# A change to a kernel

A Trainium2 kernel in Tile. Each change is traced through the code before it is run; then its result is given, and at the end why.

## The inputs

From the reference program:

~~~python
D_MODEL = 2048
BATCH = 1
SEQ = 256
DEPTH = 1
HEAD_DIM = 64
ATTN_HEADS = D_MODEL // 128
KV_HEADS = ATTN_HEADS // 4
Q_DIM = ATTN_HEADS * HEAD_DIM
KV_DIM = KV_HEADS * HEAD_DIM
WINDOW = 128
ATTN_BLOCK = 128
ROPE_THETA = 10000.0
D_INNER = D_MODEL
SSM_HEAD_DIM = 64
SSM_HEADS = D_INNER // SSM_HEAD_DIM
SSM_GROUPS = 4
D_STATE = 128
CONV_WIDTH = 4
CHUNK = 128
CONV_DIM = D_INNER + 2 * SSM_GROUPS * D_STATE
FFN_HIDDEN = -(-(8 * D_MODEL) // (3 * 256)) * 256
PLE_DIM = 256
IN_DIM = Q_DIM + 2 * KV_DIM + D_INNER + CONV_DIM + SSM_HEADS + 2 * D_MODEL
NORM_EPS = 1e-6
SSM_NORM_EPS = 1e-5
kernel_name = "hybrid_swa_sink_ssd_gated_block"
_drawn_inputs = setup_inputs
def setup_inputs(seed: int = 0) -> dict:
    key = jax.random.key(seed)
    ks = jax.random.split(key, 24)
    L = DEPTH
    ones_noise = lambda k, shape: 1.0 + 0.05 * jax.random.normal(k, shape, jnp.float32)
    dt0 = jnp.exp(jax.random.uniform(ks[5], (L, SSM_HEADS), jnp.float32, np.log(1e-3), np.log(1e-1)))
    return {
        "x": jax.random.normal(ks[0], (BATCH, SEQ, D_MODEL), jnp.float32),
        "p": jax.random.normal(ks[1], (DEPTH, BATCH, SEQ, PLE_DIM), jnp.float32),
        "positions": jnp.tile(jnp.arange(SEQ, dtype=jnp.int32)[None], (BATCH, 1)),
        "g_mix": ones_noise(ks[2], (L, D_MODEL)),
        "w_in": _dense(ks[3], (L, D_MODEL, IN_DIM), D_MODEL),
        "conv_w": _dense(ks[4], (L, CONV_WIDTH, CONV_DIM), CONV_WIDTH),
        "conv_b": 0.02 * jax.random.normal(ks[6], (L, CONV_DIM), jnp.float32),
        "dt_bias": dt0 + jnp.log(-jnp.expm1(-dt0)),
        "a_log": jnp.log(jax.random.uniform(ks[7], (L, SSM_HEADS), jnp.float32, 1.0, 16.0)),
        "d_skip": ones_noise(ks[8], (L, SSM_HEADS)),
        "g_ssd": ones_noise(ks[9], (L, D_INNER)),
        "sinks": 0.5 * jax.random.normal(ks[10], (L, ATTN_HEADS), jnp.float32),
        "w_attn_br": _dense(ks[11], (L, Q_DIM, D_MODEL), Q_DIM),
        "w_ssd_br": _dense(ks[12], (L, D_INNER, D_MODEL), D_INNER),
        "w_o": _dense(ks[13], (L, D_MODEL, D_MODEL), D_MODEL),
        "g_ffn": ones_noise(ks[14], (L, D_MODEL)),
        "w_gate": _dense(ks[15], (L, D_MODEL, FFN_HIDDEN), D_MODEL),
        "w_up": _dense(ks[16], (L, D_MODEL, FFN_HIDDEN), D_MODEL),
        "w_down": _dense(ks[17], (L, FFN_HIDDEN, D_MODEL), FFN_HIDDEN),
        "g_ple": ones_noise(ks[18], (L, D_MODEL)),
        "w_ple_gate": _dense(ks[19], (L, D_MODEL, D_MODEL), D_MODEL),
        "w_ple_proj": _dense(ks[20], (L, PLE_DIM, D_MODEL), PLE_DIM),
        "g_final": ones_noise(ks[21], (D_MODEL,)),
    }
def setup_inputs(seed=0):
    import zlib
    import numpy as np
    out = dict(_drawn_inputs(seed))
    spreads = {}
    factors = {'conv_b': 3.901, 'd_skip': 3.717, 'sinks': 8.0, 'g_ple': 7.485}
    for name, (base, spread) in spreads.items():
        noise = np.random.default_rng([zlib.crc32(name.encode()), seed]).standard_normal(out[name].shape)
        drawn = base * np.exp(spread * noise) if base else spread * noise
        out[name] = __import__('jax').numpy.asarray(drawn.astype(out[name].dtype))
    for name, factor in factors.items():
        out[name] = (out[name] * factor).astype(out[name].dtype)
    return out
~~~

## The kernel

This version passes the check below. Parts that the changes do not touch are left out, as marked.

~~~python
from collections import deque
from contextlib import ExitStack
import numpy as np
import concourse.bass as bass
import concourse.tile as tile
from concourse import mybir
from concourse._compat import with_exitstack
from concourse.masks import make_identity
F32 = mybir.dt.float32
F32R = mybir.dt.float32r
I32 = mybir.dt.int32
AF = mybir.ActivationFunctionType
ALU = mybir.AluOpType
AX = mybir.AxisListType
P = 128
D = 2048
SEQ = 256
NT = SEQ // P
KD = D // P
NB = 512
HD = 64
NH = 16
NKV = 4
SSM_H = 32
GROUPS = 4
HPG = SSM_H // GROUPS
FFN = 5632
PLE = 256
QO, KO, ZO, XO, BO, CO, DTO, GAO, GSO = 0, 1024, 1536, 3584, 5632, 6144, 6656, 6688, 8736
V_GMIX, V_GSSD, V_GFFN, V_GPLE, V_CW, V_CB = 0, 16, 32, 48, 64, 160
NVEC = 184
R_DTB, R_ALOG, R_DSK, R_SINK = 0, 32, 64, 96
NROW = 112
WARM = 7
EPS = 1e-6
SSM_EPS = 1e-5
NEG = -1.0e30
ROPE_THETA = 10000.0
RND = 12582912.0
RND_MID = RND * 2.0 ** 9
RND_HIGH = RND * 2.0 ** 18
def _two_pi_parts():
    parts, rest = [], 2.0 * np.pi
    for _ in range(3):
        e = np.floor(np.log2(rest))
        q = 2.0 ** (e - 11)
        c = np.floor(rest / q) * q
        parts.append(float(c))
        rest -= c
    parts.append(float(np.float32(rest)))
    return parts
@with_exitstack
def block_kernel(ctx: ExitStack, tc: tile.TileContext, x, x_t, p_t, positions, vecs, rows, g_final,
# ... lines 54 to 56 left out
    const = ctx.enter_context(tc.tile_pool(name="const", bufs=1))
    big_p = ctx.enter_context(tc.tile_pool(name="big", bufs=17))
    wraw_p = ctx.enter_context(tc.tile_pool(name="wraw", bufs=4))
    whi_p = ctx.enter_context(tc.tile_pool(name="whi", bufs=4))
    wlo_p = ctx.enter_context(tc.tile_pool(name="wlo", bufs=3))
    roll_p = ctx.enter_context(tc.tile_pool(name="roll", bufs=5))
    stat_p = ctx.enter_context(tc.tile_pool(name="stat", bufs=4))
    acc_p = ctx.enter_context(tc.tile_pool(name="acc", bufs=4, space=bass.MemoryType.PSUM))
    aux_p = ctx.enter_context(tc.tile_pool(name="aux", bufs=4, space=bass.MemoryType.PSUM))
    def big(shape, dtype=F32, name="big"):
        return big_p.tile(shape, dtype, name=name, tag="big")
    def roll(name="roll"):
        return roll_p.tile([P, NB], F32, name=name, tag="roll")
    def acc_tile():
        return acc_p.tile([P, NB], F32, name="acc", tag="acc")
    def aux_tile():
        return aux_p.tile([P, NB], F32, name="aux", tag="aux")
    side, heads = deque(), deque()
    def pump(n):
        for _ in range(n):
            for q in (side, heads):
                if q:
                    q.popleft()()
    def drain(*queues):
        for q in queues or (side,):
            while q:
                q.popleft()()
    def idle():
        pass
    ident = const.tile([P, P], F32, name="ident")
    make_identity(nc, ident)
    vec = const.tile([P, NVEC], F32, name="vec")
    row = const.tile([P, NROW], F32, name="row")
    def vcol(base, i):
        return vec[:, base + i:base + i + 1]
    def bcast_mid(ap, n):
        a, b = ap.shape
        return ap.unsqueeze(1).broadcast_to([a, n, b])
    def bcast_last(ap, n):
        a, b = ap.shape
        return ap.unsqueeze(2).broadcast_to([a, b, n])
    def split_to(dst, j0, ps, gains=None):
        if gains is None:
            nc.scalar.copy(out=dst[:, 0, j0:j0 + 2, :], in_=ps)
            nc.vector.tensor_tensor(out=dst[:, 1, j0:j0 + 2, :], in0=ps,
                                    in1=dst[:, 0, j0:j0 + 2, :].bitcast(F32), op=ALU.subtract)
        else:
            for j in range(2):
                nc.scalar.activation(out=dst[:, 0, j0 + j, :], in_=ps[:, j, :], func=AF.Copy,
                                     scale=gains[j])
                nc.vector.scalar_tensor_tensor(out=dst[:, 1, j0 + j, :], in0=ps[:, j, :],
                                               scalar=gains[j],
                                               in1=dst[:, 0, j0 + j, :].bitcast(F32),
                                               op0=ALU.mult, op1=ALU.subtract)
    def transpose_pair(src, col0, dst, j0, gains=None):
        ps = aux_tile().rearrange("p (j t) -> p j t", j=2)
        for j in range(2):
            for t in range(NT):
                c = col0 + j * P
                nc.tensor.transpose(out=ps[:, j, t * P:(t + 1) * P], in_=src[t][:, c:c + P],
                                    identity=ident)
        split_to(dst, j0, ps, gains)
    def feat_tiles(n, name):
        return [big([P, 2, 4, SEQ], F32R, name=name) for _ in range(n)]
    def stat(tiles, k):
        return tiles[k // 4][:, 0, k % 4, :], tiles[k // 4][:, 1, k % 4, :]
    def mean_parts(n, eps, name):
        m = const.tile([P, NT, n + 1], F32, name=name)
        nc.vector.memset(m[:, :, n:n + 1], eps)
        return m
    mhalf = const.tile([P, NT], F32, name="mhalf")
    nc.gpsimd.memset(mhalf, -0.5)
    def rsqrt_mean(parts, out_r):
        n = out_r.shape[1]
        s = stat_p.tile([P, NT], F32, name="rms_s")[:, :n]
        nc.vector.tensor_reduce(out=s, in_=parts, op=ALU.add, axis=AX.X)
        nc.gpsimd.tensor_tensor(out=out_r, in0=s, in1=mhalf[:, :n], op=ALU.pow)
    def nblock(w, col0, lhs, nk, subs=((0, NB),), pumps=1, before=None, kc=2):
        width = sum(s[1] for s in subs)
        accs = [[acc_tile() for _ in range(NT)] for _ in subs]
        for c in range(nk // kc):
            if before is not None:
                before(c)
            wr = wraw_p.tile([P, kc, width], F32, name="wr", tag="wr")
            nc.sync.dma_start(
                out=wr, in_=w[c * kc * P:(c + 1) * kc * P, col0:col0 + width].rearrange(
                    "(k p) n -> p k n", p=P))
            wh = whi_p.tile([P, kc, width], F32R, name="wh", tag="wh")
            if c == 0 and before is load_u:
                nc.vector.tensor_copy(out=wh, in_=wr)
            else:
                nc.scalar.copy(out=wh, in_=wr)
            wl = wlo_p.tile([P, kc, width], F32R, name="wl", tag="wl")
            nc.vector.tensor_tensor(out=wl, in0=wr, in1=wh.bitcast(F32), op=ALU.subtract)
            for kk in range(kc):
                for si, (s0, sn) in enumerate(subs):
                    for t in range(NT):
                        k = kc * c + kk
                        hi, lo = lhs(k)
                        o = accs[si][t][:, :sn]
                        ts = slice(t * P, (t + 1) * P)
                        cs = slice(s0, s0 + sn)
                        nc.tensor.matmul(o, hi[:, ts], wh[:, kk, cs], start=(k == 0), stop=False)
                        nc.tensor.matmul(o, hi[:, ts], wl[:, kk, cs], start=False, stop=False)
                        nc.tensor.matmul(o, lo[:, ts], wh[:, kk, cs], start=False,
                                         stop=(k == nk - 1))
            pump(pumps)
        return accs
    warm = roll("warm")
    nc.vector.memset(warm, 0.0)
    wps = aux_tile()
    for _ in range(WARM):
        nc.tensor.matmul(wps[:, 0:P], warm[:, 0:P], warm[:, P:2 * P], start=True, stop=True)
    nc.scalar.dma_start(out=vec, in_=vecs)
    warm_act = stat_p.tile([P, 2], F32, name="warm_act")
    nc.gpsimd.memset(warm_act, 0.0)
    nc.scalar.copy(out=warm_act, in_=warm_act)
    xT = [big([P, 8, SEQ], F32, name="xT") for _ in range(2)]
    sq = big([P, 2, 2, SEQ], F32, name="sq")
    ones = const.tile([P, 2], F32, name="ones")
    nc.vector.memset(ones, 1.0)
    pos_i = const.tile([P, NT], I32, name="pos_i")
    upper = const.tile([P, P], F32, name="upper")
    nc.gpsimd.memset(upper, 1.0)
    nc.gpsimd.affine_select(out=upper, in_=upper, compare_op=ALU.is_ge, fill=0.0, base=0,
                            pattern=[[1, P]], channel_multiplier=-1)
    below = const.tile([P, P], F32, name="below")
    nc.gpsimd.memset(below, 1.0)
    nc.gpsimd.affine_select(out=below, in_=below, compare_op=ALU.is_ge, fill=0.0, base=-1,
                            pattern=[[-1, P]], channel_multiplier=1)
    below_r = const.tile([P, P], F32R, name="below_r")
    nc.vector.tensor_copy(out=below_r, in_=below)
    amask = const.tile([P, 2 * P], F32, name="amask")
    nc.gpsimd.memset(amask, 0.0)
    nc.gpsimd.affine_select(out=amask, in_=amask, compare_op=ALU.is_ge, fill=NEG, base=-1,
                            pattern=[[1, 2 * P]], channel_multiplier=-1)
    nc.gpsimd.affine_select(out=amask, in_=amask, compare_op=ALU.is_ge, fill=NEG, base=P,
                            pattern=[[-1, 2 * P]], channel_multiplier=1)
    invf = const.tile([P, HD // 2], F32, name="invf")
    for i in range(HD // 2):
        f = float(np.float32(ROPE_THETA) ** np.float32(-i * 2.0 / HD))
        nc.gpsimd.memset(invf[:, i:i + 1], f)
    uT = feat_tiles(4, "uT")
    r1 = const.tile([P, NT], F32, name="r1")
    ssq1 = mean_parts(1, EPS, "ssq1")
    def pair_of(i):
        ks = slice(2 * i % 8, 2 * i % 8 + 2)
        return xT[i // 4][:, ks, :]
    def split_x(i):
        nc.sync.dma_start(out=pair_of(i), in_=x_t[:, 2 * i:2 * i + 2, :])
        split_to(uT[i // 2], 2 * (i % 2), pair_of(i), [vcol(V_GMIX, 2 * i + j) for j in range(2)])
    def square_x(i):
        nc.scalar.activation(out=sq[:, min(i, 1)], in_=pair_of(i), func=AF.Square,
                             scale=D ** -0.5)
        if i > 0:
            nc.gpsimd.tensor_tensor(out=sq[:, 0], in0=sq[:, 0], in1=sq[:, 1], op=ALU.add)
    split_at = {0: 0, 1: 1, 3: 2, 5: 3, 7: 4, 9: 5, 10: 6, 11: 7}
    square_at = {2: 0, 4: 1, 6: 2, 8: 3, 10: 4, 11: 5, 12: 6, 13: 7}
    def load_u(k):
        if k in split_at:
            split_x(split_at[k])
        if k in square_at:
            square_x(square_at[k])
        if k == 13:
            nc.gpsimd.dma_start(out=row, in_=rows.partition_broadcast(P))
            nc.gpsimd.dma_start(out=pos_i, in_=positions)
            nc.gpsimd.tensor_tensor(out=sq[:, 0, 0], in0=sq[:, 0, 0], in1=sq[:, 0, 1], op=ALU.add)
        if k == 14:
            token_sums()
    def token_sums():
        ps = aux_tile()
        for t in range(NT):
            nc.tensor.matmul(ps[:, 2 * t:2 * t + 2], sq[:, 0, 0, t * P:(t + 1) * P], ones,
                             start=True, stop=True)
        nc.vector.tensor_copy(out=ssq1[:, :, 0:1], in_=ps[:, 0:4].rearrange("p (t a) -> p t a", t=NT)[:, :, 0:1])
        rsqrt_mean(ssq1, r1)
    def lhs_u(k):
        return stat(uT, k)
    def evac_rows(ps, width, col0, dst, r):
        for t in range(NT):
            nc.scalar.activation(out=dst[t][:, col0:col0 + width], in_=ps[t][:, :width],
                                 func=AF.Copy, scale=r[:, t:t + 1])
    def conv_pair(src, col0, ctile, acc):
        ps = aux_tile().rearrange("p (j t) -> p j t", j=2)
        for j in range(2):
            for t in range(NT):
                c = col0 + j * P
                nc.tensor.transpose(out=ps[:, j, t * P:(t + 1) * P], in_=src[t][:, c:c + P],
                                    identity=ident)
        for j in range(2):
            def tap(i):
                return vcol(V_CW, i * 24 + ctile + j)
            nc.scalar.activation(out=acc[:, j, :], in_=ps[:, j, :], func=AF.Identity,
                                 scale=tap(3), bias=vcol(V_CB, ctile + j))
            for sh in (1, 2, 3):
                nc.vector.scalar_tensor_tensor(out=acc[:, j, sh:], in0=ps[:, j, :SEQ - sh],
                                               scalar=tap(3 - sh), in1=acc[:, j, sh:],
                                               op0=ALU.mult, op1=ALU.add)
    bcT = big([P, 2, GROUPS, SEQ], F32, name="bcT")
    bc_acc = {}
    brow = const.tile([P, GROUPS, P], F32, name="brow")
    def queue_bc(which, src, nt0=0):
        def pair(i):
            def run():
                if i == 0:
                    bc_acc[which] = big([P, 4, SEQ], F32, name="cacc")
                a = bc_acc[which]
                conv_pair(src, i * 2 * P, 16 + 4 * which + 2 * i, a[:, 2 * i:2 * i + 2, :])
                if i == 1:
                    nc.scalar.activation(out=bcT[:, which], in_=a, func=AF.Silu)
            return run
        side.extend((pair(0), idle, pair(1)) + (idle,) * 8)
        if which == 0:
            def tr():
                ps = aux_tile().rearrange("p (g n) -> p g n", g=GROUPS)
                for g in range(GROUPS):
                    nc.tensor.transpose(out=ps[:, g, :], in_=bcT[:, 0, g, 0:P], identity=ident)
                nc.scalar.copy(out=brow, in_=ps)
            side.append(tr)
    accs = nblock(w_in, BO, lhs_u, KD, pumps=0, before=load_u, kc=1)
    xb = [roll("xb") for _ in range(NT)]
    evac_rows(accs[0], NB, 0, xb, r1)
    queue_bc(0, xb)
    rot = const.tile([P, NT, 2, HD // 2], F32, name="rot")
    def make_rot():
        pos_f = stat_p.tile([P, NT], F32, name="pos_f")
        nc.vector.tensor_copy(out=pos_f, in_=pos_i)
        sgn = stat_p.tile([P, NT], F32, name="pos_sgn")
        nc.vector.tensor_scalar(out=sgn, in0=pos_f, scalar1=0.0, scalar2=2.0, op0=ALU.is_ge,
                                op1=ALU.mult)
        nc.vector.tensor_scalar(out=sgn, in0=sgn, scalar1=-1.0, scalar2=None, op0=ALU.add)
        nc.vector.tensor_tensor(out=pos_f, in0=pos_f, in1=sgn, op=ALU.mult)
        ang = stat_p.tile([P, NT, HD // 2], F32, name="ang")
        nc.vector.tensor_tensor(out=ang, in0=bcast_last(pos_f, HD // 2),
                                in1=bcast_mid(invf, NT), op=ALU.mult)
        k = stat_p.tile([P, NT, HD // 2], F32, name="rot_k")
        kh = stat_p.tile([P, NT, HD // 2], F32, name="rot_kh")
        km = stat_p.tile([P, NT, HD // 2], F32, name="rot_km")
        inv2pi = 1.0 / (2.0 * np.pi)
        c1, c2, c3, c4 = _two_pi_parts()
        def rnd(o, i, m):
            nc.vector.tensor_scalar(out=o, in0=i, scalar1=m, scalar2=None, op0=ALU.add)
            nc.vector.tensor_scalar(out=o, in0=o, scalar1=-m, scalar2=None, op0=ALU.add)
        def less(kk, c):
            nc.vector.scalar_tensor_tensor(out=ang, in0=kk, scalar=-c, in1=ang, op0=ALU.mult,
                                           op1=ALU.add)
        nc.vector.tensor_scalar(out=k, in0=ang, scalar1=inv2pi, scalar2=None, op0=ALU.mult)
        rnd(k, k, RND)
        rnd(kh, k, RND_HIGH)
        nc.vector.tensor_tensor(out=k, in0=k, in1=kh, op=ALU.subtract)
        rnd(km, k, RND_MID)
        nc.vector.tensor_tensor(out=k, in0=k, in1=km, op=ALU.subtract)
        for kk, c in ((kh, c1), (km, c1), (kh, c2), (k, c1), (km, c2), (kh, c3), (k, c2),
                      (km, c3), (kh, c4), (k, c3), (km, c4), (k, c4)):
            less(kk, c)
        nc.vector.tensor_scalar(out=k, in0=ang, scalar1=inv2pi, scalar2=None, op0=ALU.mult)
        rnd(k, k, RND)
        for c in (c1, c2, c3, c4):
            less(k, c)
        nc.vector.tensor_scalar(out=kh, in0=ang, scalar1=float(np.pi / 2), scalar2=None,
                                op0=ALU.add)
        nc.vector.tensor_scalar(out=km, in0=kh, scalar1=float(np.pi), scalar2=-2.0 * np.pi,
                                op0=ALU.is_gt, op1=ALU.mult)
        nc.vector.tensor_tensor(out=kh, in0=kh, in1=km, op=ALU.add)
        lim = 3.1415925
        for a, o in ((kh, 0), (ang, 1)):
            nc.vector.tensor_scalar(out=a, in0=a, scalar1=lim, scalar2=-lim, op0=ALU.min,
                                    op1=ALU.max)
            nc.scalar.activation(out=rot[:, :, o, :], in_=a, func=AF.Sin)
        nc.vector.tensor_tensor(out=sgn, in0=sgn, in1=r1, op=ALU.mult)
        for t in range(NT):
            for o, sc in ((0, r1), (1, sgn)):
                nc.vector.tensor_scalar(out=rot[:, t, o], in0=rot[:, t, o],
                                        scalar1=sc[:, t:t + 1], scalar2=None, op0=ALU.mult)
    side.append(make_rot)
    W2 = (NB + SSM_H) // 2
    accs = nblock(w_in, CO, lhs_u, KD, subs=((0, W2), (W2, W2)), kc=1)
    cb = [roll("cb") for _ in range(NT)]
    dtv = const.tile([P, NT, SSM_H], F32, name="dtv")
    for t in range(NT):
        nc.vector.scalar_tensor_tensor(out=dtv[:, t], in0=accs[1][t][:, W2 - SSM_H:W2],
                                       scalar=r1[:, t:t + 1],
                                       in1=row[:, R_DTB:R_DTB + SSM_H],
                                       op0=ALU.mult, op1=ALU.add)
    evac_rows(accs[0], W2, 0, cb, r1)
    for t in range(NT):
        nc.vector.tensor_scalar(out=cb[t][:, W2:], in0=accs[1][t][:, :NB - W2],
                                scalar1=r1[:, t:t + 1], scalar2=None, op0=ALU.mult)
    dt = const.tile([P, NT, SSM_H], F32, name="dt")
    av = const.tile([P, NT, SSM_H], F32, name="av")
    ahi = const.tile([P, NT, SSM_H], F32R, name="ahi")
    alo = const.tile([P, NT, SSM_H], F32R, name="alo")
    dstate = const.tile([P, SSM_H], F32, name="dstate")
    eacs = const.tile([P, SSM_H], F32, name="eacs")
    def make_dt():
        def t3(name):
            return stat_p.tile([P, NT, SSM_H], F32, name=name, tag="dtmp")
        e = t3("dt_e")
        nc.vector.tensor_scalar(out=e, in0=dtv, scalar1=-1.0, scalar2=None, op0=ALU.mult)
        nc.vector.tensor_tensor(out=e, in0=e, in1=dtv, op=ALU.min)
        nc.scalar.activation(out=e, in_=e, func=AF.Exp)
        s = t3("dt_s")
        nc.vector.tensor_scalar(out=s, in0=e, scalar1=2.0, scalar2=None, op0=ALU.add)
        nc.vector.reciprocal(out=s, in_=s)
        nc.vector.tensor_tensor(out=s, in0=s, in1=e, op=ALU.mult)
        s2 = t3("dt_s2")
        nc.vector.tensor_tensor(out=s2, in0=s, in1=s, op=ALU.mult)
        nc.vector.tensor_scalar(out=e, in0=s2, scalar1=1.0 / 17.0, scalar2=None, op0=ALU.mult)
        for n in (15, 13, 11, 9, 7, 5, 3):
            nc.vector.scalar_tensor_tensor(out=e, in0=e, scalar=1.0 / n, in1=s2, op0=ALU.add,
                                           op1=ALU.mult)
        nc.vector.scalar_tensor_tensor(out=e, in0=e, scalar=1.0, in1=s, op0=ALU.add,
                                       op1=ALU.mult)
        nc.vector.tensor_scalar(out=s, in0=dtv, scalar1=0.0, scalar2=None, op0=ALU.max)
        nc.vector.scalar_tensor_tensor(out=dt, in0=e, scalar=2.0, in1=s, op0=ALU.mult,
                                       op1=ALU.add)
        ea = stat_p.tile([P, SSM_H], F32, name="ea")
        nc.scalar.activation(out=ea, in_=row[:, R_ALOG:R_ALOG + SSM_H], func=AF.Exp)
        nc.vector.scalar_tensor_tensor(out=av, in0=dt, scalar=-1.0, in1=bcast_mid(ea, NT),
                                       op0=ALU.mult, op1=ALU.mult)
        nc.vector.tensor_copy(out=ahi, in_=av)
        nc.vector.tensor_tensor(out=alo, in0=av, in1=ahi.bitcast(F32), op=ALU.subtract)
    def make_decays():
        ps = aux_tile()
        nc.tensor.matmul(ps[:, 0:SSM_H], below, av[:, 0, :], start=True, stop=True)
        nc.tensor.matmul(ps[:, SSM_H:2 * SSM_H], upper, av[:, 1, :], start=True, stop=True)
        nc.scalar.activation(out=dstate, in_=ps[:, 0:SSM_H], func=AF.Exp)
        nc.scalar.activation(out=eacs, in_=ps[:, SSM_H:2 * SSM_H], func=AF.Exp)
    side.extend((make_dt, idle, idle, idle, make_decays))
    queue_bc(1, cb)
    yT = feat_tiles(4, "yT")
    ssq2 = mean_parts(GROUPS, SSM_EPS, "ssq2")
    GW = HPG * HD
    mix = {}
    def hslice(g):
        return slice(g * HPG, (g + 1) * HPG)
    def queue_decay(g):
        builds, products = [], []
        for c in range(NT):
            def build(c=c):
                rr = big([P, 2, HPG, P], F32R, name="dec_in")
                mix[g, c, "rr"] = rr
                for i, a in ((0, ahi), (1, alo)):
                    nc.gpsimd.tensor_tensor(out=rr[:, i], in0=bcast_mid(upper, HPG),
                                            in1=bcast_last(a[:, c, hslice(g)].bitcast(F32), P),
                                            op=ALU.mult)
            def mats(c=c):
                rr = mix.pop((g, c, "rr"))
                if c == 0:
                    mix[g, "m"] = big([P, NT, HPG, P], F32, name="dec")
                m = mix[g, "m"]
                for h in range(2):
                    ps = aux_tile()
                    hs = slice(h * 4, h * 4 + 4)
                    for i in range(2):
                        nc.tensor.matmul(ps, below_r, rr[:, i, hs, :], start=(i == 0),
                                         stop=(i == 1))
                    nc.scalar.activation(out=m[:, c, hs, :], in_=ps, func=AF.Exp)
                cs = slice(c * P, (c + 1) * P)
                ps = aux_tile()
                nc.tensor.matmul(ps[:, :P], bcT[:, 0, g, cs], bcT[:, 1, g, cs], start=True,
                                 stop=True)
                cbm = stat_p.tile([P, P], F32, name="cbm")
                nc.vector.tensor_tensor(out=cbm, in0=ps[:, :P], in1=upper, op=ALU.mult)
                nc.gpsimd.tensor_tensor(out=m[:, c], in0=m[:, c], in1=bcast_mid(cbm, HPG),
                                        op=ALU.mult)
            builds.append(build)
            products.append(mats)
        side.extend((builds[0], idle, builds[1], idle, products[0], idle, products[1]))
    def queue_xs(g, src):
        def conv(i):
            def run():
                if i == 0:
                    mix[g, "xc"] = big([P, 4, SEQ], F32, name="xc")
                xc = mix[g, "xc"]
                conv_pair(src, i * 2 * P, 4 * g + 2 * i, xc[:, 2 * i:2 * i + 2, :])
                if i == 1:
                    nc.scalar.activation(out=xc, in_=xc, func=AF.Silu)
            return run
        def rows_of(t):
            def run():
                xc = mix[g, "xc"]
                if t == 0:
                    mix[g, "xd"] = big([P, NT, 2, GW], F32, name="xd")
                xd = mix[g, "xd"]
                ps = aux_tile()
                for i in range(4):
                    nc.tensor.transpose(out=ps[:, i * P:(i + 1) * P],
                                        in_=xc[:, i, t * P:(t + 1) * P], identity=ident)
                psh = ps.rearrange("p (e d) -> p e d", e=HPG)
# ... lines 447 to 451 left out
                if t == 0:
                    xs = mix[g, "sz"][:, 2]
                    nc.gpsimd.tensor_tensor(
                        out=xs.rearrange("p (e d) -> p e d", e=HPG),
                        in0=xd[:, 0, 0].rearrange("p (e d) -> p e d", e=HPG),
                        in1=bcast_last(dstate[:, hslice(g)], HD), op=ALU.mult)
            return run
        def states():
            ps = aux_tile()
            nc.tensor.matmul(ps, brow[:, g, :], mix[g, "sz"][:, 2], start=True, stop=True)
            nc.scalar.copy(out=mix[g, "sz"][:, 3], in_=ps)
# ... lines 463 to 473 left out
                    nc.tensor.matmul(po, bcT[:, 1, g, P:SEQ], mix[g, "sz"][:, 3], start=True,
                                     stop=True)
# ... lines 476 to 482 left out
        def gate():
            xd, sz = mix[g, "xd"], mix.pop((g, "sz"))
            for t in range(NT):
                nc.gpsimd.tensor_tensor(out=xd[:, t, 1], in0=xd[:, t, 1], in1=sz[:, t],
                                        op=ALU.mult)
                junk = roll("junk")
                nc.scalar.activation(out=junk, in_=xd[:, t, 1], func=AF.Square, scale=D ** -0.5,
                                     accum_out=ssq2[:, t, g:g + 1])
        def flip(i):
            def run():
                xd = mix[g, "xd"]
                transpose_pair([xd[:, t, 1] for t in range(NT)], i * 2 * P, yT[g], 2 * i,
                               [vcol(V_GSSD, 4 * g + 2 * i + j) for j in range(2)])
            return run
# ... lines 497 to 506 left out
    def rope(ps, t, dst):
        pv = ps.rearrange("p (h a d) -> p h a d", h=4, a=2)
        cosb = rot[:, t, 0].unsqueeze(1).unsqueeze(1).broadcast_to([P, 4, 2, HD // 2])
        sinb = bcast_mid(rot[:, t, 1], 4)
        dv = dst.rearrange("p h (a d) -> p h a d", a=2)
        tmp = roll("rtmp")[:, :4 * HD].rearrange("p (h a d) -> p h a d", h=4, a=2)
        nc.vector.tensor_tensor(out=dv, in0=pv, in1=cosb, op=ALU.mult)
        nc.vector.tensor_tensor(out=tmp[:, :, 0], in0=pv[:, :, 1], in1=sinb, op=ALU.mult)
        nc.vector.tensor_tensor(out=tmp[:, :, 1], in0=pv[:, :, 0], in1=sinb, op=ALU.mult)
        nc.gpsimd.tensor_tensor(out=dv[:, :, 0], in0=dv[:, :, 0], in1=tmp[:, :, 0],
                                op=ALU.subtract)
        nc.gpsimd.tensor_tensor(out=dv[:, :, 1], in0=dv[:, :, 1], in1=tmp[:, :, 1], op=ALU.add)
    accs = nblock(w_in, KO, lhs_u, KD)
# ... lines 520 to 530 left out
        accs = nblock(w_in, QO + j * NB, lhs_u, KD)
# ... lines 532 to 537 left out
    def q_flip(i):
        def run():
            ps = aux_tile().rearrange("p (j t) -> p j t", j=2)
            for j in range(2):
                pi = 2 * i + j
                for t in range(NT):
                    nc.tensor.transpose(out=ps[:, j, t * P:(t + 1) * P],
                                        in_=qrot[:, t, 2 * pi:2 * pi + 2, :].rearrange(
                                            "p h d -> p (h d)"), identity=ident)
            nc.scalar.copy(out=qT[:, 2 * i:2 * i + 2, :], in_=ps)
        return run
    def k_flip():
        ps = aux_tile().rearrange("p (j t) -> p j t", j=2)
        for j in range(2):
            for t in range(NT):
                nc.tensor.transpose(out=ps[:, j, t * P:(t + 1) * P],
                                    in_=krot[:, t, 2 * j:2 * j + 2, :].rearrange(
                                        "p h d -> p (h d)"), identity=ident)
        nc.gpsimd.memset(kT, 0.0)
        for j in range(2):
            nc.scalar.copy(out=kT[0:HD, 2 * j, :], in_=ps[0:HD, j, :])
            nc.scalar.copy(out=kT[HD:P, 2 * j + 1, :], in_=ps[HD:P, j, :])
    def queue_heads(g):
        def scores():
            s = big([P, 4, 3 * P], F32, name="sc")
            mix["s", g] = s
            mx = stat_p.tile([P, NT, 4], F32, name="mx")
# ... lines 565 to 570 left out
            nc.vector.scalar_tensor_tensor(out=s[:, :, 0:P], in0=ps, scalar=HD ** -0.5,
                                           in1=bcast_mid(amask[:, P:], 4), op0=ALU.mult,
                                           op1=ALU.add)
            for i in range(2):
                ps = aux_tile().rearrange("p (h k) -> p h k", h=2)
                for h in range(2):
                    pi = (g // 2) * 4 + 2 * i + h
                    nc.tensor.matmul(ps[:, h, :], qT[:, pi, P:SEQ], kT[:, g, :], start=True,
                                     stop=True)
                nc.vector.scalar_tensor_tensor(out=s[:, 2 * i:2 * i + 2, P:], in0=ps,
                                               scalar=HD ** -0.5, in1=bcast_mid(amask, 2),
                                               op0=ALU.mult, op1=ALU.add)
            nc.vector.tensor_reduce(out=mx[:, 0], in_=s[:, :, 0:P], op=ALU.max, axis=AX.X)
            nc.vector.tensor_reduce(out=mx[:, 1], in_=s[:, :, P:], op=ALU.max, axis=AX.X)
        def soft():
            s, mx = mix["s", g], mix.pop(("mx", g))
            sink = bcast_mid(row[:, R_SINK + 4 * g:R_SINK + 4 * g + 4], NT)
            nc.vector.tensor_tensor(out=mx, in0=mx, in1=sink, op=ALU.max)
            es = stat_p.tile([P, NT, 4], F32, name="es")
            nc.vector.tensor_tensor(out=es, in0=sink, in1=mx, op=ALU.subtract)
            nc.vector.tensor_scalar(out=mx, in0=mx, scalar1=-1.0, scalar2=None, op0=ALU.mult)
            den = stat_p.tile([P, NT, 4], F32, name="den")
            for t, ks in ((0, slice(0, P)), (1, slice(P, 3 * P))):
                for h in range(4):
                    nc.scalar.activation(out=s[:, h, ks], in_=s[:, h, ks], func=AF.Exp,
                                         bias=mx[:, t, h:h + 1],
                                         accum_out=den[:, t, h:h + 1])
            nc.scalar.activation(out=es, in_=es, func=AF.Exp)
            nc.vector.tensor_tensor(out=den, in0=den, in1=es, op=ALU.add)
            nc.vector.reciprocal(out=den, in_=den)
            for t, ks in ((0, slice(0, P)), (1, slice(P, 3 * P))):
                nc.gpsimd.tensor_tensor(out=s[:, :, ks], in0=s[:, :, ks],
                                        in1=bcast_last(den[:, t], ks.stop - ks.start),
                                        op=ALU.mult)
        def p_flip():
            s = mix.pop(("s", g))
            pt = [big([P, 2, 2, 3 * P], F32R, name="pt") for _ in range(2)]
            mix["pt", g] = pt
            for a in range(2):
                for b in range(3):
                    ps = aux_tile()[:, :2 * P].rearrange("p (i k) -> p i k", i=2)
                    for i in range(2):
                        nc.tensor.transpose(out=ps[:, i, :],
                                            in_=s[:, 2 * i + a, b * P:(b + 1) * P],
                                            identity=ident)
                    bs = slice(b * P, (b + 1) * P)
                    nc.scalar.copy(out=pt[0][:, a, :, bs], in_=ps)
                    nc.vector.tensor_tensor(out=pt[1][:, a, :, bs], in0=ps,
                                            in1=pt[0][:, a, :, bs].bitcast(F32),
                                            op=ALU.subtract)
        def values():
            pt = mix.pop(("pt", g))
            ps = aux_tile().rearrange("p (i t) -> p i t", i=2)
            for kt, cs, qs in ((0, slice(0, 2 * P), slice(0, SEQ)),
                               (1, slice(2 * P, 3 * P), slice(P, SEQ))):
                for a in range(2):
                    for vi, pi in ((0, 0), (1, 0), (0, 1)):
                        nc.tensor.matmul(
                            ps[:, :, qs], vz[vi][:, kt, g, a].rearrange("p b d -> p (b d)"),
                            pt[pi][:, a, :, cs], start=(kt == 0 and a == 0 and vi + pi == 0),
                            stop=(kt == 1 and a == 1 and pi == 1))
            split_to(attnT[g // 2], 2 * (g % 2), ps)
        return scores, soft, p_flip, values
    heads.append(k_flip)
    for i in range(4):
        heads.append(q_flip(i))
    for g in (0, 2):
        for f0, f1 in zip(queue_heads(g), queue_heads(g + 1)):
            heads.extend((f0, f1, idle))
    for g in range(GROUPS):
        accs = nblock(w_in, ZO + g * NB, lhs_u, KD)
        sz = big([P, 4, NB], F32, name="sz")
        for t in range(NT):
            nc.scalar.activation(out=sz[:, t], in_=accs[0][t], func=AF.Silu, scale=r1[:, t:t + 1])
        mix[g, "sz"] = sz
        queue_decay(g)
        accs = nblock(w_in, XO + g * NB, lhs_u, KD)
        xs = [roll("xs") for _ in range(NT)]
        evac_rows(accs[0], NB, 0, xs, r1)
        queue_xs(g, xs)
    merged = [big([P, D], F32, name="merged") for _ in range(NT)]
    mergedT = None
    def cols(j):
        return slice(j * NB, (j + 1) * NB)
    for j in range(4):
        accs = nblock(w_in, GAO + j * NB, lhs_u, KD)
        for t in range(NT):
            nc.scalar.activation(out=merged[t][:, cols(j)], in_=accs[0][t], func=AF.Sigmoid,
                                 scale=r1[:, t:t + 1])
    drain(heads)
    r2 = const.tile([P, NT], F32, name="r2")
    for j in range(4):
        accs = nblock(w_attn_br, j * NB, lambda k: stat(attnT, k), 8)
        for t in range(NT):
            nc.vector.tensor_tensor(out=merged[t][:, cols(j)], in0=accs[0][t],
                                    in1=merged[t][:, cols(j)], op=ALU.mult)
    drain()
    rsqrt_mean(ssq2, r2)
    mergedT = feat_tiles(4, "mergedT")
    def queue_flip(src, dst, j, gbase=None):
        for i in range(2):
            def run(i=i):
                gains = None
                if gbase is not None:
                    gains = [vcol(gbase, 4 * j + 2 * i + jj) for jj in range(2)]
                transpose_pair(src, j * NB + i * 2 * P, dst[j], 2 * i, gains)
            side.append(run)
    for j in range(4):
        accs = nblock(w_in, GSO + j * NB, lhs_u, KD)
        gs = [roll("gs") for _ in range(NT)]
        for t in range(NT):
            nc.scalar.activation(out=gs[t], in_=accs[0][t], func=AF.Sigmoid,
                                 scale=r1[:, t:t + 1])
        accs = nblock(w_ssd_br, j * NB, lambda k: stat(yT, k), KD)
        for t in range(NT):
            nc.vector.scalar_tensor_tensor(out=gs[t], in0=accs[0][t], scalar=r2[:, t:t + 1],
                                           in1=gs[t], op0=ALU.mult, op1=ALU.mult)
            nc.vector.tensor_tensor(out=merged[t][:, cols(j)], in0=merged[t][:, cols(j)],
                                    in1=gs[t], op=ALU.add)
        queue_flip(merged, mergedT, j)
    drain()
    h = [big([P, D], F32, name="h") for _ in range(NT)]
    for t in range(NT):
        nc.gpsimd.dma_start(out=h[t], in_=x[t * P:(t + 1) * P, :])
    hT = feat_tiles(4, "hT")
    def square_sum(j, ssq):
        for t in range(NT):
            junk = roll("junk")
            nc.scalar.activation(out=junk, in_=h[t][:, cols(j)], func=AF.Square, scale=D ** -0.5,
                                 accum_out=ssq[:, t, j:j + 1])
    ssq3 = mean_parts(4, EPS, "ssq3")
    for j in range(4):
        accs = nblock(w_o, j * NB, lambda k: stat(mergedT, k), KD)
        for t in range(NT):
            nc.vector.tensor_tensor(out=h[t][:, cols(j)], in0=accs[0][t], in1=h[t][:, cols(j)],
                                    op=ALU.add)
        queue_flip(h, hT, j, V_GFFN)
        side.append(lambda j=j: square_sum(j, ssq3))
    drain()
    r3 = const.tile([P, NT], F32, name="r3")
    rsqrt_mean(ssq3, r3)
    def hidden(j, dst):
        accs = nblock(w_gate, j * NB, lambda k: stat(hT, k), KD)
        act = [roll("act") for _ in range(NT)]
        for t in range(NT):
            nc.scalar.activation(out=act[t], in_=accs[0][t], func=AF.Silu,
                                 scale=r3[:, t:t + 1])
        accs = nblock(w_up, j * NB, lambda k: stat(hT, k), KD)
        for t in range(NT):
            nc.vector.scalar_tensor_tensor(out=act[t], in0=accs[0][t], scalar=r3[:, t:t + 1],
                                           in1=act[t], op0=ALU.mult, op1=ALU.mult)
        for i in range(2):
            side.append(lambda i=i: transpose_pair(act, i * 2 * P, dst, 2 * i))
# ... lines 724 to 751 left out
    r4 = const.tile([P, NT], F32, name="r4")
    rsqrt_mean(ssq4, r4)
    ssq5 = mean_parts(5, EPS, "ssq5")
    r5 = const.tile([P, NT], F32, name="r5")
    last_h = [big([P, 4, NB], F32R, name="last_h") for _ in range(4)]
    last_l = [big([P, 4, NB], F32R, name="last_l") for _ in range(4)]
    def load_last(c):
        wr = wraw_p.tile([P, 2, NB], F32, name="wr", tag="wr")
        nc.sync.dma_start(out=wr, in_=w_ple_gate[c * 2 * P:(c + 1) * 2 * P, 3 * NB:].rearrange(
            "(k p) n -> p k n", p=P))
        ks = slice(2 * (c % 2), 2 * (c % 2) + 2)
        nc.scalar.copy(out=last_h[c // 2][:, ks], in_=wr)
        nc.vector.tensor_tensor(out=last_l[c // 2][:, ks], in0=wr,
                                in1=last_h[c // 2][:, ks].bitcast(F32), op=ALU.subtract)
    def mix_in(t, ps, pp, c0, n):
        gt = roll("gt")[:, :n]
        hc = h[t][:, c0:c0 + n]
        nc.scalar.activation(out=gt, in_=ps, func=AF.Sigmoid, scale=r4[:, t:t + 1])
        nc.vector.tensor_tensor(out=gt, in0=gt, in1=pp, op=ALU.mult)
        nc.vector.tensor_tensor(out=hc, in0=hc, in1=gt, op=ALU.add)
    def square_in(t, c0, n, i):
        junk = roll("junk")[:, :n]
        nc.scalar.activation(out=junk, in_=h[t][:, c0:c0 + n], func=AF.Square, scale=D ** -0.5,
                             accum_out=ssq5[:, t, i:i + 1])
    def gain_in(t, c0, n):
        hc = h[t][:, c0:c0 + n]
        nc.vector.tensor_tensor(out=hc, in0=hc, in1=gfin[:, c0:c0 + n], op=ALU.mult)
    def finish(t):
        ts = slice(t * P, (t + 1) * P)
        for i in range(4):
            hc = h[t][:, cols(i)]
            if i % 2 == 0:
                nc.vector.tensor_scalar(out=hc, in0=hc, scalar1=r5[:, t:t + 1], scalar2=None,
                                        op0=ALU.mult)
                nc.sync.dma_start(out=out[ts, cols(i)], in_=hc)
            else:
                nc.scalar.activation(out=hc, in_=hc, func=AF.Copy, scale=r5[:, t:t + 1])
                nc.scalar.dma_start(out=out[ts, cols(i)], in_=hc)
    steps = deque(range(8))
    def run_ahead(c):
        if c % 2 and steps:
            load_last(steps.popleft())
    def projected(j):
        accs = nblock(w_ple_proj, j * NB, lambda k: stat(pT, k), PLE // P)
        pp = [roll("pp") for _ in range(NT)]
        for t in range(NT):
            nc.vector.tensor_copy(out=pp[t], in_=accs[0][t])
        return pp
# ... lines 800 to 802 left out
        accs = nblock(w_ple_gate, j * NB, lambda k: stat(h2T, k), KD,
                      before=run_ahead if j else None)
# ... lines 805 to 810 left out
        ts = slice(t * P, (t + 1) * P)
# ... lines 812 to 827 left out
_OUTS = [((1, SEQ, D), "float32")]
def _layout(inputs):
    def a(name):
        return np.ascontiguousarray(inputs[name])
    def by_partition(v):
        return v.reshape(-1, P).T
    def features_on_partitions(v):
        return np.ascontiguousarray(v.reshape(SEQ, -1, P).transpose(2, 1, 0))
# ... lines 836 to 857 left out
def kernel(**inputs):
# ... lines 859 to 862 left out
    for name, arr in _layout(inputs).items():
        arrays[f"in_{name}_dram"] = arr
        args.append(nc.dram_tensor(f"in_{name}_dram", arr.shape, mybir.dt.from_np(arr.dtype),
                                   kind="ExternalInput").ap())
    for i, (shape, dtype) in enumerate(_OUTS):
        args.append(nc.dram_tensor(f"out_{i}_dram", (SEQ, D), mybir.dt.from_np(np.dtype(dtype)),
# ... lines 869 to 874 left out
~~~

## The check

Each version is built for the chip and then run in the instruction-level simulator with its race detector on. The run must end, and the outputs must be finite and agree with the reference within bounds. A version can fail by a data race, a semaphore race, a deadlock, NaN or inf, wrong values, a read of memory that it has not written, or a refusal by the build. The simulator fills memory that was never written with NaN and refuses most reads of bytes that still belong to an earlier tile. Tile gives a tile its slot at its first write; tiles of one tag take their slots in the order in which the code first writes them, while other ready work may be reordered; a deadlock over slots is found when the kernel is built.

## Change 1, to the kernel above

~~~diff
--- before.py
+++ after.py
@@ -142,10 +142,7 @@
                 out=wr, in_=w[c * kc * P:(c + 1) * kc * P, col0:col0 + width].rearrange(
                     "(k p) n -> p k n", p=P))
             wh = whi_p.tile([P, kc, width], F32R, name="wh", tag="wh")
-            if c == 0 and before is load_u:
-                nc.vector.tensor_copy(out=wh, in_=wr)
-            else:
-                nc.scalar.copy(out=wh, in_=wr)
+            nc.scalar.copy(out=wh, in_=wr)
             wl = wlo_p.tile([P, kc, width], F32R, name="wl", tag="wl")
             nc.vector.tensor_tensor(out=wl, in0=wr, in1=wh.bitcast(F32), op=ALU.subtract)
             for kk in range(kc):
@@ -162,6 +159,30 @@
                                          stop=(k == nk - 1))
             pump(pumps)
         return accs
+    def sweep(w, cols0, lhs, nk, before):
+        accs = [[acc_tile() if i == 0 else aux_tile() for _ in range(NT)]
+                for i in range(len(cols0))]
+        for k in range(nk):
+            before(k)
+            wr = wraw_p.tile([P, len(cols0), NB], F32, name="wr", tag="wr")
+            for i, c0 in enumerate(cols0):
+                nc.sync.dma_start(out=wr[:, i], in_=w[k * P:(k + 1) * P, c0:c0 + NB])
+            wh = whi_p.tile([P, len(cols0), NB], F32R, name="wh", tag="wh")
+            wl = wlo_p.tile([P, len(cols0), NB], F32R, name="wl", tag="wl")
+            parts = [slice(i, i + 1) for i in range(len(cols0))] if k == 0 else [slice(None)]
+            for i in parts:
+                nc.scalar.copy(out=wh[:, i], in_=wr[:, i])
+                nc.vector.tensor_tensor(out=wl[:, i], in0=wr[:, i], in1=wh[:, i].bitcast(F32),
+                                        op=ALU.subtract)
+            hi, lo = lhs(k)
+            for i in range(len(cols0)):
+                for t in range(NT):
+                    o = accs[i][t]
+                    ts = slice(t * P, (t + 1) * P)
+                    nc.tensor.matmul(o, hi[:, ts], wh[:, i], start=(k == 0), stop=False)
+                    nc.tensor.matmul(o, hi[:, ts], wl[:, i], start=False, stop=False)
+                    nc.tensor.matmul(o, lo[:, ts], wh[:, i], start=False, stop=(k == nk - 1))
+        return accs
     warm = roll("warm")
     nc.vector.memset(warm, 0.0)
     wps = aux_tile()
@@ -172,7 +193,7 @@
     nc.gpsimd.memset(warm_act, 0.0)
     nc.scalar.copy(out=warm_act, in_=warm_act)
     xT = [big([P, 8, SEQ], F32, name="xT") for _ in range(2)]
-    sq = big([P, 2, 2, SEQ], F32, name="sq")
+    sq = [big([P, 4, SEQ], F32, name="sq") for _ in range(2)]
     ones = const.tile([P, 2], F32, name="ones")
     nc.vector.memset(ones, 1.0)
     pos_i = const.tile([P, NT], I32, name="pos_i")
@@ -205,30 +226,30 @@
     def split_x(i):
         nc.sync.dma_start(out=pair_of(i), in_=x_t[:, 2 * i:2 * i + 2, :])
         split_to(uT[i // 2], 2 * (i % 2), pair_of(i), [vcol(V_GMIX, 2 * i + j) for j in range(2)])
+    sums = aux_tile()
     def square_x(i):
-        nc.scalar.activation(out=sq[:, min(i, 1)], in_=pair_of(i), func=AF.Square,
-                             scale=D ** -0.5)
-        if i > 0:
-            nc.gpsimd.tensor_tensor(out=sq[:, 0], in0=sq[:, 0], in1=sq[:, 1], op=ALU.add)
-    split_at = {0: 0, 1: 1, 3: 2, 5: 3, 7: 4, 9: 5, 10: 6, 11: 7}
+        s = sq[i % 2][:, 2 * (i // 2 % 2):2 * (i // 2 % 2) + 2]
+        nc.scalar.activation(out=s, in_=pair_of(i), func=AF.Square, scale=D ** -0.5)
+        for j in range(2):
+            for t in range(NT):
+                nc.tensor.matmul(sums[:, 2 * t:2 * t + 2], s[:, j, t * P:(t + 1) * P], ones,
+                                 start=(i == 0 and j == 0 and t == 0),
+                                 stop=(i == 7 and j == 1 and t == NT - 1))
+    split_at = {0: (0, 1), 2: (2,), 4: (3,), 6: (4,), 8: (5,), 10: (6,), 11: (7,)}
     square_at = {2: 0, 4: 1, 6: 2, 8: 3, 10: 4, 11: 5, 12: 6, 13: 7}
     def load_u(k):
-        if k in split_at:
-            split_x(split_at[k])
+        for i in split_at.get(k, ()):
+            split_x(i)
         if k in square_at:
             square_x(square_at[k])
         if k == 13:
             nc.gpsimd.dma_start(out=row, in_=rows.partition_broadcast(P))
             nc.gpsimd.dma_start(out=pos_i, in_=positions)
-            nc.gpsimd.tensor_tensor(out=sq[:, 0, 0], in0=sq[:, 0, 0], in1=sq[:, 0, 1], op=ALU.add)
         if k == 14:
             token_sums()
     def token_sums():
-        ps = aux_tile()
-        for t in range(NT):
-            nc.tensor.matmul(ps[:, 2 * t:2 * t + 2], sq[:, 0, 0, t * P:(t + 1) * P], ones,
-                             start=True, stop=True)
-        nc.vector.tensor_copy(out=ssq1[:, :, 0:1], in_=ps[:, 0:4].rearrange("p (t a) -> p t a", t=NT)[:, :, 0:1])
+        nc.vector.tensor_copy(out=ssq1[:, :, 0:1],
+                              in_=sums[:, 0:4].rearrange("p (t a) -> p t a", t=NT)[:, :, 0:1])
         rsqrt_mean(ssq1, r1)
     def lhs_u(k):
         return stat(uT, k)
@@ -273,10 +294,17 @@
                     nc.tensor.transpose(out=ps[:, g, :], in_=bcT[:, 0, g, 0:P], identity=ident)
                 nc.scalar.copy(out=brow, in_=ps)
             side.append(tr)
-    accs = nblock(w_in, BO, lhs_u, KD, pumps=0, before=load_u, kc=1)
+    mix = {}
+    accs = sweep(w_in, (BO, ZO), lhs_u, KD, load_u)
     xb = [roll("xb") for _ in range(NT)]
     evac_rows(accs[0], NB, 0, xb, r1)
     queue_bc(0, xb)
+    def gate_rows(g, ps):
+        sz = big([P, 4, NB], F32, name="sz")
+        for t in range(NT):
+            nc.scalar.activation(out=sz[:, t], in_=ps[t], func=AF.Silu, scale=r1[:, t:t + 1])
+        mix[g, "sz"] = sz
+    gate_rows(0, accs[1])
     rot = const.tile([P, NT, 2, HD // 2], F32, name="rot")
     def make_rot():
         pos_f = stat_p.tile([P, NT], F32, name="pos_f")
@@ -387,7 +415,6 @@
     yT = feat_tiles(4, "yT")
     ssq2 = mean_parts(GROUPS, SSM_EPS, "ssq2")
     GW = HPG * HD
-    mix = {}
     def hslice(g):
         return slice(g * HPG, (g + 1) * HPG)
     def queue_decay(g):
@@ -638,11 +665,10 @@
         for f0, f1 in zip(queue_heads(g), queue_heads(g + 1)):
             heads.extend((f0, f1, idle))
     for g in range(GROUPS):
-        accs = nblock(w_in, ZO + g * NB, lhs_u, KD)
-        sz = big([P, 4, NB], F32, name="sz")
-        for t in range(NT):
-            nc.scalar.activation(out=sz[:, t], in_=accs[0][t], func=AF.Silu, scale=r1[:, t:t + 1])
-        mix[g, "sz"] = sz
+        if g > 0:
+            gate_rows(g, nblock(w_in, ZO + g * NB, lhs_u, KD)[0])
+        else:
+            side.extend((idle,) * 8)
         queue_decay(g)
         accs = nblock(w_in, XO + g * NB, lhs_u, KD)
         xs = [roll("xs") for _ in range(NT)]
~~~

### Trace

1. The diff in its order.
   - `nblock`: the `load_u` arm is gone, so `wh` is always copied by ScalarE.
   - `sweep`: new. Tags `acc` (2 tiles), `aux` (2 tiles), `wr`/`wh`/`wl` of [P,2,512].
   - `sq`: two `big` tiles of [P,4,SEQ].
   - `sums = aux_tile()`: held over the sweep; the square sums become matmuls into its columns 0:4.
   - `split_at` holds tuples; `token_sums` only copies and calls `rsqrt_mean`.
   - `mix = {}` moves up; `gate_rows` makes `sz`; B and the first Z block share one sweep.
   - The `g` loop: `g == 0` skips its `nblock` and queues eight idles.

2. Are all columns of `uT` written before `lhs(k)` reads them? `split_x(i)` fills k = 2i and 2i+1.
   - k=0 runs i=0,1 (columns 0 to 3), k=2 runs i=2 (4,5), k=4 gives 6,7, k=6 gives 8,9, k=8 gives 10,11, k=10 gives 12,13, k=11 gives 14,15.
   - `before(k)` stands ahead of the matmuls of k. Every read has its writer earlier: k=4 at trip 2, k=14 at trip 11.
   - `square_x` runs i=0 at k=2, i=1 at 4, i=5 at 11, i=7 at 13, each after its split. `token_sums` at 14 follows the last.

3. Does the new `sq` indexing lose data? `sq[i % 2][:, 2 * (i // 2 % 2):...]` gives i=0 to tile 0, 0:2; i=1 to tile 1, 0:2; i=2 to tile 0, 2:4; i=3 to tile 1, 2:4; i=4 to tile 0, 0:2 again. The matmuls of i=0 are traced before the activation of i=4, so Tile orders that overwrite behind them. Each pair is consumed before its half is reused.

4. Is the accumulation in `sums` right with one `start`?
   - First trip i=0: j=0, t=0 writes columns 0:2 with start true; t=1 writes 2:4 with start false.
   - The Trainium skill's page PSUM — Partial Sum Buffer says a `first_mm` matmul clears the written-bits of its whole 2 KiB bank on the quadrants written. M is 128, so all four quadrants are cleared, and columns 2:4 find clear bits and overwrite.
   - i=0, j=1 finds bits set and adds. Up to i=7, j=1, t=1 each column gets 16 contributions. A second start never occurs.
   - Could t=1 run ahead of the starting matmul? Both sit on TensorE and depend on the same activation; Tile keeps two TensorE instructions on one bank in queue order, and the TensorE page states that matmuls start and complete in program order.
   - The read takes columns 0 and 2 of 0:4, all written. Columns 0:2 never see stop true, but the PSUM page reports `last_mm` as without observable effect on hardware.

5. Do other groups share that bank? `accs` and `sums` are separate tiles, each [P,512] fp32, one full bank. The interleaved start at k=0 of `accs` clears only its own banks.

6. Aux slots: four. First writes run `wps`, `accs[1][0]`, `accs[1][1]` (k=0), `sums` (k=2). That is four at most, with `wps` finished before. `pump` is not called in `sweep`, so no fifth is asked. `conv_pair` then takes the slot of `wps` or `sums`; `accs[1]` is released by the two Silu activations, which need only `r1` from k=14. The `acc` tag holds two here.

7. Shapes and legality in `sweep`. At k=0, `parts` are slices 0:1 and 1:2, so `wh[:, i]` is [P,1,512] on both sides; later `slice(None)` covers [P,2,512]. `wh[:, i]` in the matmul uses an integer, [P,512]: 512 fp32, one bank. The two DMAs fill both halves of `wr`. A `wr` of 2·512·4 = 4096 bytes equals the old kc=2 size, so no pool grows. The fp32 matmul with `ones` of [P,2] has the earlier operands. Accumulators in aux are read by ScalarE, which may read PSUM.

8. Names: `mix` exists before `gate_rows(0, ...)`; the second `mix = {}` is removed, so `mix[0, "sz"]` survives to `states` and `gate`. `nblock(...)[0]` hands over the list indexed by t. `idle` is defined early. `sums` is bound before `load_u` runs.

9. Do the `big` slots (17) hold with `sz` for g=0 alive early? During the sweep: `xT` 2, `sq` 2, `uT` 4 makes 8; `sz` makes 9; then `bcT` and `cacc`. The K and Q projection lines are left out; `sz` adds one to that stretch, which the printed names leave well under 17.

10. The main loop: the eight idles keep side against heads. Heads 0 to 7 run in XO of g=0 beside idles; heads 8 to 15 run in ZO of g=1 beside `queue_decay(0)`, formerly in XO of g=0. The tightest trip is its fifth, taking the projection tiles as `big`: `uT` 4, `bcT`, `qT`, `kT`, `vz` 2 is 9; `sz` 10; one `dec_in` and `dec` 12; `sc` 13; `pt` 4 gives 17. The same set coexisted before, with no addition.

11. What is added is `sz` of g=1 during XO of g=1; counting `qT` and `kT` as still held, at most: 10 with one `attnT`, two `sz` 12, `dec` 13, `xc` 14, two `sc` 16, `xd` 17. Then `xc` goes. Could `p_flip(2)` at the eighth trip, wanting two `pt`, block for ever? If `gate(0)` were still behind it in the code, its printed lines need `xd` and `sz`, already placed, and a `junk` roll, not a new `big` tile. Other ready work may be reordered, so those slots come free. The list of `queue_xs` items is left out, so the exact trip is not fixed.

12. Rolls (5): `xs` of g is written at pump 8+16g. With N items in `queue_xs`, its conversion ends near pump 18+(7+N)g. For `xs` of g=3 to overlap that of g=1, N would have to exceed 31. At most four `xs` tiles and one `junk` coexist. The later side work of g=3 falls into GAO, where `heads` is already empty (29 items against 56 pumps), so `qT`, `kT`, `vz` are free for `merged`; `drain()` still precedes the reads of `yT` and `ssq2`.

13. Weighing: no certain fault was met. The riskiest new access is the start=False matmul into `sums[:, 2:4]`, closed by `start=(i == 0 and j == 0 and t == 0)` clearing the bank. The remaining doubt is a slot cycle in `big` through the unseen lines of `queue_xs`. The forecast is that the version should pass.

Verdict before the run: it passes the check (chance of passing: 84 in 100).

### Result

The version passed the check. It also gave the right result on a Trainium2 chip.

## Why change 1 passed

A near version deadlocked:

~~~text
DeadlockException: Deadlock detected!
Tile pt_2004 (needed by I-2009, InstTensorTensor from kernel.py::645) is waiting for a slot of tag 'big' of pool 'big' (bufs=17); all of that tag's slots are held by bcT_169, dec_1679, kk_974, pt_1944, pt_1945, pt_2003, qT_1550, sc_1766, sz_571, uT_161, uT_162, uT_163, uT_164, vz_975, vz_976, xc_1826, xd_1994.
Tile aux_2025 (needed by I-2026, InstMatmult from kernel.py::640) is waiting for a slot of tag 'aux' (without tag= or offset=, a tile's tag is its name) of pool 'aux' (bufs=4); all of that tag's slots are held by aux_2005, aux_2010, aux_2015, aux_2020.
[cut]
~~~

From that version to this one:

~~~diff
--- before.py
+++ after.py
@@ -668,4 +668,6 @@
         if g > 0:
             gate_rows(g, nblock(w_in, ZO + g * NB, lhs_u, KD)[0])
+        else:
+            side.extend((idle,) * 8)
         queue_decay(g)
         accs = nblock(w_in, XO + g * NB, lhs_u, KD)
~~~

The tightest place is the `big` tag, with 17 slots, when `p_flip` for g=1 runs. `p_flip(0)` and `p_flip(1)` are heads 11 and 12 counted from 0, so they fall in trips 4 and 5 of the ZO block of g=1.

Without `side.extend((idle,) * 8)`, `queue_decay(0)` is used up during XO of g=0, and `queue_xs(0)` then runs beside those two heads. The message lists four `uT`, `bcT`, `qT`, `kk` (likely `kT`), two `vz`, `sz`, `dec`, `xc`, `xd`, `sc` and three `pt`: 17. The fourth, `pt_2004`, is the eighteenth. Its subtract, I-2009, likely in `p_flip`, would let the first of its aux tiles go, as the subtracts after it would the others. All four aux slots are held, and I-2026 waits for a fifth. `values`, which would release the first `pt` pair, stands later and also calls `aux_tile()`, so the ring likely closes there.

With the eight idles, XO of g=0 consumes them. In trip 5, `products[0]` has released one `dec_in`. What remains is the ten long-lived tiles, `dec`, one `dec_in`, one `sc` and four `pt`: exactly 17.

The kernel before the change had the same pairing, because its ZO block for g=0 pumped heads 0 to 7. The rule comes from the code's `bufs=17` and the message.

The trace in hindsight. The forecast was right. Step 10 decided it: it found the fifth trip and counted 17 with the idles in place. Step 9 rested on left-out projection lines. Step 11 guessed, in "Other ready work may be reordered, so those slots come free", and weighed `big` tiles alone. The near message shows that aux tiles held by a blocked `p_flip` can close the ring, which no step considered. Step 13 ranked the `sums` flag as riskiest, while the near run broke on the slots of step 10. The pass settles the open doubts about `big` slots for this build, including the later `p_flip(2)`, and the chip run gave the right result with the single `start` on `sums`.

To carry over. When a block that pumps work queues is moved or dropped, recount which items of each queue now run in the same trip, and add up the slots of the shared tag together with the PSUM tiles that a blocked writer would hold.
